# A change to a kernel

A Trainium2 kernel in Tile. Each change is traced through the code before it is run; then its result is given, and at the end why.

## The inputs

From the reference program:

~~~python
D_MODEL = 1024
BATCH = 1
SEQ = 256
DEPTH = 2
N_EVEN = (DEPTH + 1) // 2
N_ODD = DEPTH // 2
D_FF = 2816
N_MOD = 9
EPS = 1e-6
ATT_HEADS = 4
ATT_QK_DIM = 64
ATT_V_DIM = 2 * ATT_QK_DIM
QK_COLS = ATT_HEADS * 2 * ATT_QK_DIM
ATT_WIDTH = ATT_HEADS * ATT_V_DIM
Q_BLOCK = 128
POOL_WINDOWS = (2, 4, 8, 16)
POOL_GROUPS = len(POOL_WINDOWS)
POOL_WIDTH = D_MODEL // 2
POOL_GROUP_DIM = POOL_WIDTH // POOL_GROUPS
AB_IN_WIDTH = 2 * QK_COLS + ATT_WIDTH + POOL_WIDTH
MIX_WIDTH = ATT_WIDTH + POOL_WIDTH
CONV_WIDTH = D_MODEL
CONV_K = 3
DEPTH_2 = 1
ROPE_THETA = 500000.0
NORM_EPS = 1e-6
MLA_HEADS = 8
MLA_NOPE = 64
MLA_ROPE = 32
MLA_V = 64
KV_LORA = 4 * MLA_V
Q_LORA = 3 * KV_LORA
ATTN_Q_BLOCK = 128
MOBA_HEADS = 8
MOBA_HD = 64
MOBA_ROT = MOBA_HD // 4
MOBA_BLOCK = 256
MOBA_TOPK = 3
MOBA_Q_CHUNK = 32
N_GROUPS = 4
EXPERTS_PER_GROUP = 8
N_EXPERTS = N_GROUPS * EXPERTS_PER_GROUP
EXPERT_TOPK = 2
EXPERT_FF = 256
EXPERT_BLOCK = 256
IN_WIDTH = sum(IN_SPLITS)
def setup_inputs(seed=0):
    out = dict(first_inputs(seed))
    for name, value in second_inputs(seed + 1).items():
        if name != "x":
            out[name + "_2"] = value
    return out
def setup_inputs(seed=0):
    import zlib
    import numpy as np
    out = dict(_drawn_inputs(seed))
    spreads = {}
    factors = {'qk_norm_g': 3.026,
     'lambda_q1': 8.0,
     'attn_norm_2': 8.0,
     'q_norm_2': 8.0,
     'kv_norm_2': 8.0,
     'ffn_norm_2': 4.344,
     'b_router_group_2': 7.728,
     'b_router_expert_2': 8.0,
     'final_norm_2': 2.805}
    for name, (base, spread) in spreads.items():
        noise = np.random.default_rng([zlib.crc32(name.encode()), seed]).standard_normal(out[name].shape)
        drawn = base * np.exp(spread * noise) if base else spread * noise
        out[name] = jnp.asarray(drawn.astype(out[name].dtype))
    for name, factor in factors.items():
        out[name] = (out[name] * factor).astype(out[name].dtype)
    return out
~~~

## The kernel

This version passes the check below. Parts that the changes do not touch are left out, as marked.

~~~python
from contextlib import ExitStack
import concourse.bass as bass
import concourse.tile as tile
from concourse import mybir
F32 = mybir.dt.float32
F32R = mybir.dt.float32r
BF16 = mybir.dt.bfloat16
I32 = mybir.dt.int32
AF = mybir.ActivationFunctionType
ALU = mybir.AluOpType
AX = mybir.AxisListType
PSUM = bass.MemoryType.PSUM
P = 128
D = 1024
T = 256
NF = 11
EPS = 1e-6
NRAW = 3
NW = 2
NM8 = 4
CAP = 32
NEG = -1.0e30
BIG = 64.0
VEC = {}
_o = 0
for _n, _w in (("c", 8), ("norm_g", 48), ("b_ada", 144), ("gq", 1), ("gk", 1), ("subln", 1),
               ("pool_scale", 4), ("conv_w", 24), ("attn_norm", 8), ("q_norm", 6), ("kv_norm", 2),
               ("ffn_norm", 8), ("lam", 4), ("br", 36)):
    VEC[_n] = (_o, _w)
    _o += _w
NVEC = _o
CST = {}
_o = 0
for _n, _w in (("ident", 128), ("mask", 128), ("utri", 128), ("iota", 32), ("corr", 64), ("blk", 2)):
    CST[_n] = (_o, _w)
    _o += _w
NCST = _o
class K:
    def __init__(self, tc, A, out, dbg=None):
        self.tc, self.nc, self.A, self.out, self.dbg = tc, tc.nc, A, out, dbg or {}
        self.last_dma = None
    def debug(self, name, t):
        if name in self.dbg:
            self.nc.sync.dma_start(self.dbg[name], t)
    def build(self):
        with ExitStack() as ctx:
            tc = self.tc
            e = ctx.enter_context
            self.cp = e(tc.tile_pool(name="cp", bufs=1))
            self.raw = e(tc.tile_pool(name="raw", bufs=NRAW))
            self.wp = e(tc.tile_pool(name="wp", bufs=NW))
            self.rp = e(tc.tile_pool(name="rp", bufs=1))
            self.m8p = e(tc.tile_pool(name="m8p", bufs=NM8))
            self.tp = e(tc.tile_pool(name="tp", bufs=8))
            self.sp = e(tc.tile_pool(name="sp", bufs=3))
            self.pacc = e(tc.tile_pool(name="pacc", bufs=4, space=PSUM))
            self.pgu = e(tc.tile_pool(name="pgu", bufs=3, space=PSUM))
            self.pmi = e(tc.tile_pool(name="pmi", bufs=1, space=PSUM))
            self.body()
    def t1(self, dt=F32):
        return self.tp.tile([P, T], dt, tag="t1", name="t1", bufs=8)
    def t2(self, dt=F32):
        return self.tp.tile([P, 2 * T], dt, tag="t2", name="t2", bufs=4)
    def pp(self):
        return self.tp.tile([P, 768], F32, tag="pp", name="pp", bufs=2)
    def m8(self, dt=F32):
        t = self.m8p.tile([P, 8, T], dt, tag="m8", name="m8")
        return t[:, 0:4, :], t[:, 4:8, :]
    def gap_begin(self, a, b):
        nc = self.nc
        aH = self.rp.tile([P, 8, T + 2], F32R, tag="xaH", name="xaH")
        aL = self.rp.tile([P, 8, T + 2], F32R, tag="xaL", name="xaL")
        nc.scalar.copy(aH[:, :, T:T + 1], b.unsqueeze(2))
        nc.vector.tensor_tensor(aH[:, :, T + 1:T + 2], b.unsqueeze(2), aH[:, :, T:T + 1].bitcast(F32), op=ALU.subtract)
        return {"a": a, "b": b, "aH": aH, "aL": aL}
    def gap_chunk(self, n, k):
        nc = self.nc
        g = n["a"][:, k:k + 1]
        nc.scalar.activation(n["aH"][:, k, :T], self.xT[:, k, :], AF.Copy, scale=g)
        nc.vector.scalar_tensor_tensor(n["aL"][:, k, :T], self.xT[:, k, :], g, n["aH"][:, k, :T].bitcast(F32),
                                       op0=ALU.mult, op1=ALU.subtract)
    def gap_end(self, n, stat):
        ps = self.rstd_rows(stat)
        rb = self.tp.tile([P, T], F32, tag="rb", name="rb", bufs=1)
        self.nc.scalar.copy(rb, ps[:, :T])
        n["rb"] = rb
        n["h"] = self.h_tiles()
        for k in range(8):
            self.h_chunk(k, n["h"], rb, n["a"], n["b"], k >= 2)
    def pair(self, src0, src1, xH, xL, n, ready=None):
        w = [self.split(src0, 8, T), self.split(src1, 8, T)]
        pss = [self.gu(), self.acc(), self.gu(), self.acc()]
        mm = self.nc.tensor.matmul
        for k in range(8):
            if ready is not None and k % 2 == 0:
                ready(k // 2)
            for i in range(4):
                wh, wl = w[i // 2]
                c = slice((i % 2) * P, (i % 2) * P + P)
                mm(pss[i][:, :n], wh[:, k, c], xH[:, k, :n], start=(k == 0), stop=False, skip_group_check=True)
                mm(pss[i][:, :T], wh[:, k, c], xL[:, k, :T], start=False, stop=False, skip_group_check=True)
                mm(pss[i][:, :n], wl[:, k, c], xH[:, k, :n], start=False, stop=(k == 7), skip_group_check=True)
        return pss
    def gap_fin(self, n, ps):
        nc = self.nc
        col = self.small(1, tag="gc")
        nc.vector.tensor_reduce(col, ps[:, T:T + 2], AX.X, ALU.add)
        t = self.t1()
        nc.vector.tensor_tensor(t, ps[:, :T], n["rb"], op=ALU.mult)
        return t, col
    def a4(self, dt=F32):
        return self.tp.tile([P, 4, T], dt, tag="a4", name="a4", bufs=2)
    def small(self, w, dt=F32, tag="s"):
        return self.sp.tile([P, w], dt, tag=f"{tag}{w}", name=f"sm{w}")
    def acc(self):
        return self.pacc.tile([P, 512], F32, tag="acc", name="acc")
    def gu(self):
        return self.pgu.tile([P, 512], F32, tag="gu", name="gu")
    def mi(self):
        return self.pmi.tile([P, 512], F32, tag="mi", name="mi")
    def set_ring(self, raw, wsp):
        self.ring, self.ri, self.wring, self.wi = raw, 0, wsp, 0
    def slot(self):
        kind = self.ring[self.ri % len(self.ring)]
        self.ri += 1
        if kind == "m8":
            return self.m8p.tile([P, 2048], F32, tag="m8", name="raw")
        return self.raw.tile([P, 2048], F32, tag="raw", name="raw")
    def load(self, src, n=2048):
        r = self.slot()
        self.dma(r[:, :n], src)
        return r
    def dma(self, dst, src):
        d = self.nc.sync.dma_start(dst, src)
        if self.last_dma is not None:
            self.tc.add_manual_dep(d.ins, self.last_dma.name, mybir.DependencyInfo(
                mybir.DependencyClass.NoSync, mybir.DependencyReason.DATA), reason="loads in order")
        self.last_dma = d.ins
    def split(self, src, nk, n):
        r = self.load(src, nk * n)
        if self.wring[self.wi % len(self.wring)] == "mix":
            wh = self.rp.tile([P, 2048], F32R, tag="mixH", name="wh")
            wl = self.rp.tile([P, 2048], F32R, tag="mixL", name="wl")
        else:
            wh = self.wp.tile([P, 2048], F32R, tag="wh", name="wh")
            wl = self.wp.tile([P, 2048], F32R, tag="wl", name="wl")
        self.wi += 1
        w = nk * n
        self.nc.scalar.copy(wh[:, :w], r[:, :w])
        self.nc.vector.tensor_tensor(wl[:, :w], r[:, :w], wh[:, :w].bitcast(F32), op=ALU.subtract)
        v = lambda t: t[:, :w].rearrange("p (k n) -> p k n", k=nk)
        return v(wh), v(wl)
    def mm3(self, out, wh, wl, xh, xl, start, stop):
        mm = self.nc.tensor.matmul
        mm(out, wh, xh, start=start, stop=False, skip_group_check=True)
        mm(out, wh, xl, start=False, stop=False, skip_group_check=True)
        mm(out, wl, xh, start=False, stop=stop, skip_group_check=True)
    def v(self, name, i=0, n=None):
        o, w = VEC[name]
        return self.vec[:, o + i:o + i + (w - i if n is None else n)]
    def k(self, name, i=0, n=None):
        o, w = CST[name]
        return self.cst[:, o + i:o + i + (w - i if n is None else n)]
    def mod_col(self, l, i):
        return self.sp.tile([P, 8], F32, tag=f"mod{i}", name="col", bufs=2)
    def bias(self, l, i):
        o = VEC["b_ada"][0] + (l * 9 + i) * 8
        return self.vec[:, o:o + 8]
    def rows_to_col(self, ps, l, i):
        nc = self.nc
        ev = self.t1()
        nc.vector.tensor_copy(ev, ps[:, :T])
        pt = self.gu()
        for h in range(2):
            nc.tensor.transpose(pt[:, h * P:h * P + P], ev[:, h * P:h * P + P], self.ident)
        col = self.mod_col(l, i)
        src = pt[:, :T].rearrange("p (h j z) -> p h j z", h=2, j=4)[:, :, :, 0]
        nc.vector.tensor_tensor(col.rearrange("p (j h) -> p h j", h=2), src, self.bias(l, i).rearrange("p (j h) -> p h j", h=2), op=ALU.add)
        return col
    def gemv_mm(self, l, i, ps):
        nc = self.nc
        for t in range(4):
            g = self.load(self.A["w_ada"][l * 9 + i - 2, t]).rearrange("p (k n) -> p k n", k=2)
            for kk in range(2):
                k = 2 * t + kk
                for j in range(4):
                    nc.tensor.matmul(ps[32 * j:32 * j + 32, :T], self.cpad[:, k, :], g[:, kk, T * j:T * j + T],
                                     start=(k == 0), stop=(k == 7), skip_group_check=True,
                                     tile_position=(0, 32 * j))
            yield
    def gemv_pieces(self, l, i, res):
        ps = self.gu()
        yield from self.gemv_mm(l, i, ps)
        res[(l, i)] = self.rows_to_col(ps, l, i)
    def gemv_steps(self, l, i, res):
        nc = self.nc
        acc = self.tp.tile([P, 1088], F32, tag="u", name="gacc", bufs=2)[:, :D]
# ... lines 198 to 213 left out
    def first_cols(self, i, q, col):
        nc = self.nc
        g = self.load(self.A["w_ada0"][i, q]).rearrange("p (k n) -> p k n", k=8)
        ps = self.acc()
# ... lines 218 to 222 left out
        ev = self.t1()
        nc.vector.tensor_copy(ev, ps[:, :T])
        pt = self.acc()
        for h in range(2):
            nc.tensor.transpose(pt[:, h * P:h * P + P], ev[:, h * P:h * P + P], self.ident)
        o = col[:, 2 * q:2 * q + 2]
        s2 = self.small(2, tag="fc")
        nc.vector.tensor_reduce(s2, pt[:, :T].rearrange("p (h j z) -> p h j z", h=2, j=4)[:, :, :, 0], AX.X, ALU.add)
        nc.vector.tensor_tensor(o, s2, self.bias(0, i)[:, 2 * q:2 * q + 2], op=ALU.add)
    def scale_col(self, l, n, col):
        a = self.sp.tile([P, 8], F32, tag="acol", name="acol", bufs=4)
        self.nc.vector.scalar_tensor_tensor(a, col, 1.0, self.v("norm_g", (l * 3 + n) * 8, 8), op0=ALU.add, op1=ALU.mult)
        return a
    def sq_add(self, src, stat, fold=False, last=False):
        nc = self.nc
        s = self.tp.tile([P, 512], F32, tag="sq", name="sq", bufs=3)
        nc.scalar.activation(s, src, AF.Square)
        if stat and not last:
            nc.gpsimd.tensor_tensor(stat[0][0], stat[0][0], s, op=ALU.add)
        else:
            stat.append([s, 2])
        if fold:
            t = stat[0][0]
            nc.gpsimd.tensor_tensor(t[:, :T], t[:, :T], t[:, T:], op=ALU.add)
            stat[0][1] = 1
    def col_sum(self, stat):
        st = self.mi()
        pieces = [(s, h) for s, hs in stat for h in range(hs)]
        for n, (s, h) in enumerate(pieces):
            for tt in range(2):
                self.nc.tensor.matmul(st[:, tt:tt + 1], s[:, h * T + tt * P:h * T + tt * P + P], self.ones[:, :1],
                                      start=(n == 0 and tt == 0), stop=(n == len(pieces) - 1), skip_group_check=True)
        return st
    def rsqrt(self, st, n, w=2):
        nc = self.nc
        ms = self.small(w)
        nc.vector.tensor_scalar(ms, st, 1.0 / n, EPS, op0=ALU.mult, op1=ALU.add)
        r = self.small(w, tag="r")
        nc.gpsimd.tensor_tensor(r, ms, self.mhalf[:, :w], op=ALU.pow)
        return r
    def bcast(self, rcol, ps=None):
        ps = self.mi() if ps is None else ps
        for tt in range(2):
            self.nc.tensor.transpose(ps[:, tt * P:tt * P + P], rcol[:, tt:tt + 1].to_broadcast([P, P]), self.ident)
        return ps
    def h_tiles(self):
        return (self.rp.tile([P, 8, T], F32R, tag="hH", name="hH"), self.rp.tile([P, 8, T], F32R, tag="hL", name="hL"))
    def rstd_rows(self, stat):
        return self.bcast(self.rsqrt(self.col_sum(stat)[:, :2], D))
    def h_chunk(self, k, h, rb, a, b, pool=False):
        nc = self.nc
        hH, hL = h
        t, f = self.t1(), self.t1()
        (nc.gpsimd if pool else nc.vector).tensor_tensor(t, self.xT[:, k, :], rb[:, :T], op=ALU.mult)
        if k % 2 == 0:
            nc.scalar.activation(hH[:, k, :], t, AF.Identity, bias=b[:, k:k + 1], scale=a[:, k:k + 1])
            nc.vector.tensor_scalar(f, t, a[:, k:k + 1], b[:, k:k + 1], op0=ALU.mult, op1=ALU.add)
        else:
            nc.scalar.activation(f, t, AF.Identity, bias=b[:, k:k + 1], scale=a[:, k:k + 1])
            nc.scalar.copy(hH[:, k, :], f)
        nc.vector.tensor_tensor(hL[:, k, :], f, hH[:, k, :].bitcast(F32), op=ALU.subtract)
    def split_act(self, src, oH, oL):
        nc = self.nc
        nc.scalar.copy(oH, src)
        nc.vector.tensor_tensor(oL, src, oH.bitcast(F32), op=ALU.subtract)
    def add_res(self, d, srcs, g, stat, nxt=None):
        nc = self.nc
        for j in range(2):
            x = self.xT[:, 2 * d + j, :]
            if g is None:
                nc.vector.tensor_tensor(x, srcs[j], x, op=ALU.add)
            else:
                nc.vector.scalar_tensor_tensor(x, srcs[j], g[:, 2 * d + j:2 * d + j + 1], x, op0=ALU.mult, op1=ALU.add)
        self.sq_add(self.xT[:, 2 * d:2 * d + 2, :].rearrange("p a b -> p (a b)"), stat, d == 2, d == 3)
        if nxt is not None:
            for j in range(2):
                self.gap_chunk(nxt, 2 * d + j)
    def ffn(self, l, j, n, steps, count, ready=None):
        nc = self.nc
        hH, hL = n["h"]
        accs = []
        prev = None
        per = [4 * count * (i + 1) // 8 - 4 * count * i // 8 for i in range(8)]
        def down(prev, p, last):
            aH, aL = prev
            wh, wl = self.split(self.A["ffn_wd"][l, j, p], 2, D)
            if p == 0:
                accs.extend(self.acc() for _ in range(4))
            order = ([(f, d) for f in range(2) for d in range(8)] if not last
                     else [(f, d) for d in range(8) for f in range(2)])
            for f, d in order:
                self.mm3(accs[d // 2][:, (d % 2) * T:(d % 2) * T + T], wh[:, f, d * P:d * P + P], wl[:, f, d * P:d * P + P],
                         aH[:, f, :], aL[:, f, :], start=(p == 0 and f == 0 and d % 2 == 0), stop=(last and f == 1))
        for p in range(NF):
            a4 = self.a4(F32R)
            aH, aL = a4[:, 0:2, :], a4[:, 2:4, :]
            if p == 0:
                g, u = self.A["ffn_wg"][l, j, 0], self.A["ffn_wu"][l, j, 0]
                pss = self.pair(g, u, hH, hL, T, ready) if ready else self.pair(g, u, n["aH"], n["aL"], T + 2)
            else:
                gh, gl = self.split(self.A["ffn_wg"][l, j, p], 8, T)
                uh, ul = self.split(self.A["ffn_wu"][l, j, p], 8, T)
            for f in range(2):
                s, a = self.t1(), self.t1()
                if p > 0:
                    ps = self.gu()
                    c = slice(f * P, f * P + P)
                    for z, (wh, wl) in enumerate(((gh, gl), (uh, ul))):
                        for k in range(8):
                            self.mm3(ps[:, z * T:z * T + T], wh[:, k, c], wl[:, k, c], hH[:, k, :], hL[:, k, :],
                                     start=(k == 0 and z == 0), stop=(k == 7))
                    pg, pu = ps[:, :T], ps[:, T:]
                elif ready:
                    pg, pu = pss[f][:, :T], pss[2 + f][:, :T]
                if p == 0 and not ready:
                    tg, cg = self.gap_fin(n, pss[f])
                    nc.scalar.activation(s, tg, AF.Silu, bias=cg[:, 0:1])
                    tu, cu = self.gap_fin(n, pss[2 + f])
                    nc.vector.scalar_tensor_tensor(a, tu, cu[:, 0:1], s, op0=ALU.add, op1=ALU.mult)
                else:
                    nc.scalar.activation(s, pg, AF.Silu)
                    nc.vector.tensor_tensor(a, s, pu, op=ALU.mult)
                self.split_act(a, aH[:, f, :], aL[:, f, :])
            if prev is not None:
                down(prev, p - 1, False)
            prev = (aH, aL)
            if p >= 2:
                for _ in range(per[min(p - 2, len(per) - 1)]):
                    next(steps, None)
        for _ in steps:
            pass
        down(prev, NF - 1, True)
        return accs
    def ffn_res(self, accs, g, nxt):
        hg = self.sp.tile([P, 8], F32, tag="hg", name="hg", bufs=2)
        self.nc.vector.tensor_scalar(hg, g, 0.5, None, op0=ALU.mult)
        stat = []
        for d in range(4):
            self.add_res(d, (accs[d][:, :T], accs[d][:, T:]), hg, stat, nxt)
        return stat
    def proj_pieces(self, src, nk, cols, xH, xL, evac):
        wh, wl = self.split(src, nk, cols)
        ps = self.gu()
        for f in range(cols // P):
            for k in range(nk):
                self.mm3(ps[:, f * T:f * T + T], wh[:, k, f * P:f * P + P], wl[:, k, f * P:f * P + P],
                         xH[:, k, :], xL[:, k, :], start=(k == 0 and f == 0), stop=(k == nk - 1))
            if f == cols // P - 1:
                evac(ps)
            yield
    def proj(self, src, nk, cols, xH, xL):
        got = []
        for _ in self.proj_pieces(src, nk, cols, xH, xL, got.append):
            pass
        return got[0]
    def tok_pieces(self, src, nk, cols, xH, xL, evac):
        wh, wl = self.split(src, nk, cols)
        ps = self.gu()
        for tt in range(2):
            c = slice(tt * P, tt * P + P)
            for k in range(nk):
                self.mm3(ps[:, tt * cols:tt * cols + cols], xH[:, k, c], xL[:, k, c], wh[:, k, :], wl[:, k, :],
                         start=(k == 0 and tt == 0), stop=(k == nk - 1))
            if tt == 1:
                evac(ps)
            yield
    def proj_tok(self, src, nk, cols, xH, xL):
        got = []
        for _ in self.tok_pieces(src, nk, cols, xH, xL, got.append):
            pass
        return got[0]
    def outproj(self, name, nk, xH, xL, g, order=None, nxt=None):
        order = list(range(nk)) if order is None else order
        stat = []
        for d in range(4):
            wh, wl = self.split(self.A[name][d], nk, T)
            pss = []
            for f in range(2):
                ps = self.acc()
                for i, k in enumerate(order):
                    self.mm3(ps[:, :T], wh[:, k, f * P:f * P + P], wl[:, k, f * P:f * P + P],
                             xH[:, k, :], xL[:, k, :], start=(i == 0), stop=(i == nk - 1))
                pss.append(ps[:, :T])
            self.add_res(d, pss, g, stat, nxt)
        return stat
    def mixer0(self, n, filler, steps, res):
        nc, A = self.nc, self.A
        hH, hL = n["h"]
        (qg, kr), (vt, sq0), (sq1, dT), (oS, osq) = self.m8(), self.m8(), self.m8(), self.m8()
        sq = (sq0, sq1)
        st = self.mi()
        gqk = self.small(1)
        nc.vector.tensor_tensor(gqk, self.v("gq"), self.v("gk"), op=ALU.mult)
        pss = self.pair(A["w_in_ab"][0], A["w_in_ab"][1], n["aH"], n["aL"], T + 2)
        for i in range(4):
            t, c = self.gap_fin(n, pss[i])
            nc.vector.tensor_scalar(qg[:, i, :], t, c[:, 0:1], gqk[:, 0:1], op0=ALU.add, op1=ALU.mult)
            nc.scalar.activation(sq0[:, i, :], t, AF.Square, bias=c[:, 0:1])
        next(steps, None)
        for i in range(2):
            ps = self.proj(A["w_in_ab"][2 + i], 8, T, hH, hL)
            self.wring, self.wi = ["w"], 0
            nc.vector.tensor_copy(kr[:, 2 * i:2 * i + 2, :].rearrange("p a b -> p (a b)"), ps)
            nc.scalar.activation(sq1[:, 2 * i:2 * i + 2, :].rearrange("p a b -> p (a b)"), ps, AF.Square)
            next(steps, None)
        rs = []
        for qk in range(2):
            for tt in range(2):
                for hd in range(4):
                    o = qk * 16 + tt * 8 + hd * 2
                    nc.tensor.matmul(st[:, o:o + 2], sq[qk][:, hd, tt * P:tt * P + P], self.k("blk"),
                                     start=True, stop=True, skip_group_check=True)
            rs.append(self.rsqrt(st[:, qk * 16:qk * 16 + 16], 64, 16))
        for _ in steps:
            pass
        def v_evac(i):
            def f(ps):
                nc.scalar.copy(vt.rearrange("p (t a) b -> p t (a b)", t=2)[:, :, i * T:i * T + T],
                               ps.rearrange("p (t b) -> p t b", t=2))
            return f
# ... lines 443 to 455 left out
        for tt in range(2):
# ... lines 457 to 463 left out
        uT = self.tp.tile([P, 4, 272], F32, tag="u", name="uT", bufs=2)
        nc.gpsimd.memset(uT[:, :, 0:16], 0.0)
        mixH = self.rp.tile([P, 8, T], F32R, tag="mixH", name="mixH")
        mixL = self.rp.tile([P, 8, T], F32R, tag="mixL", name="mixL")
# ... lines 468 to 470 left out
        def u_evac(i):
            def f(ps):
                nc.scalar.copy(uT[:, 2 * i:2 * i + 2, 16:], ps.rearrange("p (a b) -> p a b", a=2))
            return f
        def pool(g):
            cur = uT[:, g, :]
            for i in range(g + 1):
                s = 1 << i
                nx = self.t2()[:, :272]
                nc.gpsimd.memset(nx[:, 0:16], 0.0)
                nc.vector.tensor_tensor(nx[:, 16:], cur[:, 16:], cur[:, 16 - s:272 - s], op=ALU.add)
                cur = nx
            nc.vector.tensor_tensor(cur[:, 16:32], cur[:, 16:32], self.k("corr", g * 16, 16), op=ALU.mult)
            nc.vector.scalar_tensor_tensor(dT[:, g, :], cur[:, 16:], 1.0 / (2 << g), uT[:, g, 16:], op0=ALU.mult, op1=ALU.subtract)
        def pool_mm(g):
            ps = self.gu()
            nc.tensor.matmul(ps[:, :T], pw[:, g * P:g * P + P], dT[:, g, :], start=True, stop=True)
            sc = self.v("pool_scale", g, 1)
            nc.scalar.activation(mixH[:, 4 + g, :], ps[:, :T], AF.Copy, scale=sc)
            nc.vector.scalar_tensor_tensor(mixL[:, 4 + g, :], ps[:, :T], sc, mixH[:, 4 + g, :].bitcast(F32),
                                           op0=ALU.mult, op1=ALU.subtract)
        def pools():
            for g in range(4):
                pool(g)
                pool_mm(g)
            yield
# ... lines 497 to 557 left out
        def chain(*gs):
            for g in gs:
                yield from g
# ... lines 561 to 568 left out
    def pipeline(heads, fill):
        live, todo = [], list(heads)
        while live or todo:
            if todo:
                live.append(todo.pop(0))
            live = [h for h in live if next(h, "end") != "end"]
            next(fill, None)
    def mixer1(self, n, steps):
        nc, A = self.nc, self.A
        hH, hL = n["h"]
        o = VEC["conv_w"][0]
        for d in range(4):
            cs = self.t2()
            if d == 0:
                pss = self.pair(A["w_in_c"][4], A["w_in_c"][8], n["aH"], n["aL"], T + 2)
            else:
                pc = self.proj(A["w_in_c"][4 + d], 8, T, hH, hL)
                nc.scalar.copy(cs, pc)
                next(steps, None)
                px = self.proj(A["w_in_c"][8 + d], 8, T, hH, hL)
            next(steps, None)
            vp = self.pp()[:, :516].rearrange("p (a b) -> p a b", a=2)
            nc.gpsimd.memset(vp[:, :, 0:2], 0.0)
            if d == 0:
                for a in range(2):
                    tc_, cc = self.gap_fin(n, pss[a])
                    tx, cx = self.gap_fin(n, pss[2 + a])
                    nc.scalar.activation(cs[:, a * T:a * T + T], tc_, AF.Identity, bias=cc[:, 0:1])
                    nc.vector.scalar_tensor_tensor(vp[:, a, 2:], tx, cx[:, 0:1], cs[:, a * T:a * T + T], op0=ALU.add, op1=ALU.mult)
            else:
                nc.vector.tensor_tensor(vp[:, :, 2:], cs.rearrange("p (a b) -> p a b", a=2), px.rearrange("p (a b) -> p a b", a=2), op=ALU.mult)
            ys = []
            for a in range(2):
                k = 2 * d + a
                w = [self.vec[:, o + j * 8 + k:o + j * 8 + k + 1] for j in range(3)]
                y = self.t1()
                nc.scalar.activation(y, vp[:, a, 0:T], AF.Copy, scale=w[0])
                nc.vector.scalar_tensor_tensor(y, vp[:, a, 1:T + 1], w[1], y, op0=ALU.mult, op1=ALU.add)
                nc.vector.scalar_tensor_tensor(y, vp[:, a, 2:T + 2], w[2], y, op0=ALU.mult, op1=ALU.add)
                ys.append(y)
            pb = self.proj(A["w_in_c"][d], 8, T, hH, hL)
            if d == 0:
                self.wring, self.wi = ["w"], 0
                mixH = self.rp.tile([P, 8, T], F32R, tag="mixH", name="mixH")
                mixL = self.rp.tile([P, 8, T], F32R, tag="mixL", name="mixL")
            for a in range(2):
                nc.vector.tensor_tensor(ys[a], ys[a], pb[:, a * T:a * T + T], op=ALU.mult)
                self.split_act(ys[a], mixH[:, 2 * d + a, :], mixL[:, 2 * d + a, :])
            next(steps, None)
        for _ in steps:
            pass
        return mixH, mixL
# ... lines 621 to 624 left out
        for tt in range(2):
# ... lines 626 to 630 left out
        for tt in range(2):
# ... lines 632 to 640 left out
        for tt in range(2):
# ... lines 642 to 644 left out
        ri = self.small(2, tag="ri")
        nc.vector.reciprocal(ri, sm)
        for tt in range(2):
# ... lines 648 to 667 left out
    def block2(self, stat):
        nc, A = self.nc, self.A
        hH, hL = self.h_tiles()
# ... lines 671 to 675 left out
        rope = self.raw.tile([P, 2048], F32, tag="raw", name="rope")
# ... lines 677 to 681 left out
        rb = self.tp.tile([P, T], F32, tag="rb", name="rb", bufs=1)
# ... lines 683 to 685 left out
        cqH = self.rp.tile([P, 8, T], F32R, tag="mixH", name="cqH")
        cqL = self.rp.tile([P, 8, T], F32R, tag="mixL", name="cqL")
        def comp(i, norm, H, L, sq):
            ps = self.proj(A["w_in"][i], 8, T, hH, hL)
            for a in range(2):
                g = self.v(norm[0], norm[1] + a, 1)
                nc.scalar.activation(H[:, a, :], ps[:, a * T:a * T + T], AF.Copy, scale=g)
                nc.vector.scalar_tensor_tensor(L[:, a, :], ps[:, a * T:a * T + T], g, H[:, a, :].bitcast(F32), op0=ALU.mult, op1=ALU.subtract)
            self.sq_add(ps, sq)
        def comb(sq, n):
            st = self.col_sum(sq)
            ms = self.small(2)
            r2 = self.small(2, tag="r2")
            nc.vector.tensor_tensor(r2, rcol, rcol, op=ALU.mult)
            nc.vector.scalar_tensor_tensor(ms, st[:, :2], 1.0 / n, r2, op0=ALU.mult, op1=ALU.mult)
            nc.vector.tensor_scalar(ms, ms, EPS, None, op0=ALU.add)
            r = self.small(2, tag="r")
            nc.gpsimd.tensor_tensor(r, ms, self.mhalf[:, :2], op=ALU.pow)
            c = self.sp.tile([P, 2], F32, tag=f"comb{n}", name="comb", bufs=1)
            nc.vector.tensor_tensor(c, r, rcol, op=ALU.mult)
            return c
# ... lines 707 to 709 left out
        def moba(i):
            dst = qb if i < 2 else kb
            ps = self.proj(A["w_in"][4 + i], 8, T, hH, hL)
            x = self.t2()
            nc.scalar.copy(x, ps)
            for a in range(2):
                xa = x[:, a * T:a * T + T]
                s = self.t1()
                nc.vector.stream_shuffle(s, xa, m8)
                nc.vector.tensor_tensor(xa, xa, rt[:, 2, :], op=ALU.mult)
                nc.vector.tensor_tensor(s, s, rt[:, 3, :], op=ALU.mult)
                nc.vector.tensor_tensor(dst[:, 2 * (i % 2) + a, :], xa, s, op=ALU.add)
        sq = []
# ... lines 723 to 732 left out
        ps = self.gu()
# ... lines 734 to 741 left out
        krope = self.tp.tile([P, T], F32, tag="krope", name="krope", bufs=1)
# ... lines 743 to 748 left out
        rk = self.tp.tile([P, T], F32, tag="rk", name="rk", bufs=1)
# ... lines 750 to 754 left out
            def f(ps):
                if i < 2:
                    for a in range(2):
                        for z in range(2):
                            nc.scalar.copy(Q[i][0:64, 2 * a + z, :], ps[64 * z:64 * z + 64, a * T:a * T + T])
                    return
                for a in range(2):
                    x = self.t1()
                    nc.scalar.copy(x, ps[:, a * T:a * T + T])
                    s = self.t1()
                    nc.vector.stream_shuffle(s, x, m16)
                    nc.vector.tensor_tensor(x, x, rt[:, 0, :], op=ALU.mult)
                    nc.vector.tensor_tensor(s, s, rt[:, 1, :], op=ALU.mult)
                    for j in range(4):
                        nc.vector.tensor_tensor(Q[a][64:96, j, :], x[32 * j:32 * j + 32], s[32 * j:32 * j + 32], op=ALU.add)
# ... lines 770 to 793 left out
        def gate_evac(z, i, j):
            def f(pg):
                if i == 0 and j == 0:
                    gt.extend(self.m8())
                nc.vector.tensor_tensor(gt[2 * z + i][:, 2 * j:2 * j + 2, :], pg.rearrange("p (a b) -> p a b", a=2),
                                        rb.unsqueeze(1).to_broadcast([P, 2, T]), op=ALU.mult)
            return f
        def chain():
            for i in range(3):
                yield from self.proj_pieces(A["w_uq"][i], 6, T, cqH, cqL, q_evac(i))
            yield from kv()
            for z in range(2):
                for i in range(2):
                    for j in range(2):
                        yield from self.proj_pieces(A["w_in"][10 + 4 * z + 2 * i + j], 8, T, hH, hL, gate_evac(z, i, j))
        ox = [self.rp.tile([P, 8, T + 2], F32R, tag=t, name="o") for t in ("xaH", "xaL")]
# ... lines 810 to 824 left out
        mH = self.rp.tile([P, 8, T], F32R, tag="mixH", name="mH")
        mL = self.rp.tile([P, 8, T], F32R, tag="mixL", name="mL")
# ... lines 827 to 847 left out
    def first_index(self, val, mx, n, shape, iota):
        nc = self.nc
        eq = self.sp.tile([P] + shape, F32, tag=f"eq{n}", name="eq", bufs=2)
        nc.vector.tensor_tensor(eq, val, mx.to_broadcast([P] + shape), op=ALU.is_equal)
        c = self.sp.tile([P] + shape, F32, tag=f"cd{n}", name="cd", bufs=2)
        nc.vector.scalar_tensor_tensor(c, eq, -BIG, iota, op0=ALU.mult, op1=ALU.add)
        ix = self.sp.tile([P, 2, 1], F32, tag="ix", name="ix", bufs=2)
        nc.vector.tensor_reduce(ix, c, AX.X, ALU.min)
        oh = self.sp.tile([P] + shape, F32, tag=f"oh{n}", name="oh", bufs=2)
        nc.vector.tensor_tensor(oh, c, ix.to_broadcast([P] + shape), op=ALU.is_equal)
        return oh
    def moe(self, stat):
        nc, tc, A = self.nc, self.tc, self.A
        wr = self.tp.tile([P, 8, 36], F32, tag="wr", name="wr", bufs=1)
        nc.sync.dma_start(wr.rearrange("p a b -> p (a b)"), A["w_router"])
        fbY = self.m8p.tile([P, 2048], F32, tag="m8", name="fbY")
# ... lines 864 to 869 left out
        def fetch(upto):
            while state["n"] < min(upto, len(order)):
# ... lines 872 to 876 left out
                if kind == "raw":
                    t = self.raw.tile([P, 2048], F32, tag="raw", name="ex")
                elif kind == "m8":
                    t = self.m8p.tile([P, 2048], F32, tag="m8", name="ex")
                elif kind in ("wh", "wl"):
                    t = self.wp.tile([P, 2048], F32, tag=kind, name="ex")
                else:
                    t = self.rp.tile([P, 2048], F32, tag=kind, name="ex")
                self.dma(t, src)
                self.exq[(g, i)] = t
                state["n"] += 1
        fetch(len(kinds))
        o = VEC["ffn_norm"][0]
        xtok = self.rp.tile([P, 2, D], F32, tag="mixH", name="xtok")
        xres = self.rp.tile([P, 2, D], F32, tag="mixL", name="xres")
        lg = self.mi()
        for k in range(8):
            y = self.t1()
            nc.scalar.activation(y, self.xT[:, k, :], AF.Copy, scale=self.vec[:, o + k:o + k + 1])
            for tt in range(2):
                nc.tensor.matmul(lg[:, tt * 36:tt * 36 + 36], y[:, tt * P:tt * P + P], wr[:, k, :],
                                 start=(k == 0 and tt == 0), stop=(k == 7), skip_group_check=True)
        lgs = self.sp.tile([P, 72], F32, tag="lgs", name="lgs", bufs=1)
        nc.vector.tensor_copy(lgs, lg[:, :72])
        rcol = self.rsqrt(self.col_sum(stat)[:, :2], D)
        L = self.sp.tile([P, 2, 36], F32, tag="L", name="L", bufs=1)
        for tt in range(2):
# ... lines 904 to 912 left out
        G, E = L[:, :, 0:4], L[:, :, 4:36]
        st = lambda w, tag, b=1: self.sp.tile([P, 2, w], F32, tag=tag, name=tag, bufs=b)
# ... lines 915 to 923 left out
        em = self.sp.tile([P, 2, 8, 4], F32, tag="em", name="em", bufs=1)
        for tt in range(2):
# ... lines 926 to 953 left out
        SEL, W = st(32, "SEL"), st(32, "W")
        for tt in range(2):
# ... lines 956 to 959 left out
        selb = self.sp.tile([P, 2, 32], BF16, tag="selb", name="selb", bufs=1)
# ... lines 961 to 980 left out
        accs = [self.acc() for _ in range(4)]
        def prep(g):
            R = self.t2()
# ... lines 984 to 987 left out
            SR = R[:, T:]
            SW = self.t1()
# ... lines 990 to 1048 left out
        for tt in range(2):
# ... lines 1050 to 1062 left out
    def overflow(self, mxi, rank, W, rcol, xres):
        nc, tc, A = self.nc, self.tc, self.A
        n = nc.values_load(mxi[0:1, 0:1], min_val=0, max_val=T, skip_runtime_bounds_check_because="a count of tokens")
        with tc.If(n > CAP):
            wov = self.sp.tile([P, 2, 32], F32, tag="wov", name="wov", bufs=1)
# ... lines 1068 to 1074 left out
            for ex in range(32):
# ... lines 1076 to 1078 left out
                for z, nm in enumerate(("w_exp_gate", "w_exp_up")):
                    w = self.rp.tile([P, 8, T], F32, tag="hL", name="ow")
# ... lines 1081 to 1090 left out
                w = self.rp.tile([P, 8, T], F32, tag="hL", name="ow").rearrange("p a b -> p (a b)")
# ... lines 1092 to 1102 left out
    def body(self):
        nc, A = self.nc, self.A
        self.vec = self.cp.tile([P, NVEC], F32, name="vec")
        self.cst = self.cp.tile([P, NCST], F32, name="cst")
        nc.sync.dma_start(self.vec, A["vecs"])
        nc.sync.dma_start(self.cst, A["cst"])
        self.xT = self.cp.tile([P, 8, T], F32, name="xT")
        nc.sync.dma_start(self.xT.rearrange("p a b -> p (a b)"), A["x"])
        self.ident = self.k("ident")
        self.ones = self.cp.tile([P, P], F32, name="ones")
        nc.vector.memset(self.ones, 1.0)
        self.mhalf = self.cp.tile([P, 32], F32, name="mhalf")
        nc.vector.memset(self.mhalf, -0.5)
        bt = self.cp.tile([P, 4, P], BF16, name="bt")
# ... lines 1117 to 1119 left out
        self.cpad = self.cp.tile([P, 8, 32], F32, name="cpad")
        nc.vector.memset(self.cpad, 0.0)
        nc.scalar.activation(self.cpad[:, :, 0], self.v("c"), AF.Silu)
        ffn_ring = (["raw"] * NRAW + ["m8"] * NM8, ["w", "w", "mix"])
        self.set_ring(*ffn_ring)
        stat = []
# ... lines 1126 to 1128 left out
        a0 = self.sp.tile([P, 8], F32, tag="acol", name="acol", bufs=4)
        rb = self.rstd_rows(stat)
        h = self.h_tiles()
        def ready(q):
            for i in (1, 0):
                self.first_cols(i, q, m[(0, i)])
            c = slice(2 * q, 2 * q + 2)
            nc.vector.scalar_tensor_tensor(a0[:, c], m[(0, 1)][:, c], 1.0, self.v("norm_g", 2 * q, 2), op0=ALU.add, op1=ALU.mult)
            for k in (2 * q, 2 * q + 1):
                self.h_chunk(k, h, rb, a0, m[(0, 0)])
        def steps(*ids):
            for i in ids:
                yield from self.gemv_steps(*i, m)
        plan = [[(0, 2), (0, 3), (0, 4), (0, 5)], [], [(0, 8), (1, 0), (1, 1), (1, 2)],
                [(1, 3), (1, 4), (1, 5), (1, 6)], [], [(1, 8)]]
        begin = lambda l, i: self.gap_begin(self.scale_col(l, i, m[(l, 3 * i + 1)]), m[(l, 3 * i)])
        n = {"h": h}
        for l in range(2):
            accs = self.ffn(l, 0, n, steps(*plan[3 * l]), len(plan[3 * l]), ready if l == 0 else None)
            if l == 0:
                self.set_ring(["raw"], ["w", "w", "mix"])
            n = begin(l, 1)
            self.gap_end(n, self.ffn_res(accs, m[(l, 2)], n))
            self.debug(f"x{l}a", self.xT)
            if l == 1:
                self.set_ring(*ffn_ring)
            if l == 0:
                mh, ml = self.mixer0(n, [(0, 7)], self.gemv_pieces(0, 6, m), m)
            else:
                mh, ml = self.mixer1(n, self.gemv_pieces(1, 7, m))
            n = begin(l, 2)
            self.gap_end(n, self.outproj("w_out_c" if l else "w_out_ab", 8, mh, ml, m[(l, 5)],
                                         None if l else [0, 1, 2, 3, 4, 5, 6, 7], n))
            self.debug(f"x{l}b", self.xT)
            self.set_ring(*ffn_ring)
            accs = self.ffn(l, 1, n, steps(*plan[3 * l + 2]), len(plan[3 * l + 2]))
            n = begin(1, 0) if l == 0 else None
            stat = self.ffn_res(accs, m[(l, 8)], n)
            if l == 0:
                self.gap_end(n, stat)
            self.debug(f"x{l}c", self.xT)
        self.set_ring(["raw"], ["w"])
        stat = self.block2(stat)
        self.debug("x2", self.xT)
        self.moe(stat)
def _layout(i):
    import numpy as np
    f = np.float32
    def kp(w):
        w = np.asarray(w)
        s = w.shape
        return np.swapaxes(w.reshape(s[:-2] + (s[-2] // P, P, s[-1])), -3, -2)
    def grans(w, n):
        w = kp(w)
        k = w.shape[1]
        return w.reshape(P, k, -1, n).transpose(2, 0, 1, 3).reshape(-1, P, k * n)
    def cols(v):
        v = np.asarray(v)
        return v.reshape(-1, P).T
# ... lines 1188 to 1223 left out
    def put(n, a):
        b, w = VEC[n]
        vec[:a.shape[0], b:b + w] = a
# ... lines 1227 to 1243 left out
    cst = np.zeros((P, NCST), f)
    def putc(n, a):
        b, w = CST[n]
        cst[:, b:b + w] = a
    r = np.arange(P)
    putc("ident", (r[:, None] == r[None, :]).astype(f))
    putc("mask", np.where(r[None, :] > r[:, None], f(NEG), f(0)))
    putc("utri", (r[:, None] < r[None, :]).astype(f))
    putc("iota", np.broadcast_to(np.arange(32, dtype=f), (P, 32)))
    corr = np.stack([f(w) / np.minimum(np.arange(16) + 1, w).astype(f) for w in (2, 4, 8, 16)])
    putc("corr", np.broadcast_to(corr.reshape(-1), (P, 64)))
    putc("blk", np.stack([r < 64, r >= 64], 1).astype(f))
    o["cst"] = cst
    def tables(rot):
        half = rot // 2
        inv = np.power(f(500000.0), -np.arange(half, dtype=f) / f(half)).astype(f)
        ang = np.arange(T, dtype=f)[:, None] * inv[None, :]
        return np.cos(ang).astype(f).T, np.sin(ang).astype(f).T
    c, s = tables(32)
    C1, S1 = np.tile(np.concatenate([c, c]), (4, 1)), np.tile(np.concatenate([-s, s]), (4, 1))
    c, s = tables(16)
    C2 = np.tile(np.concatenate([c, c, np.ones((48, T), f)]), (2, 1))
    S2 = np.tile(np.concatenate([-s, s, np.zeros((48, T), f)]), (2, 1))
    o["rope"] = np.concatenate([C1, S1, C2, S2], 1)
    return {k: np.ascontiguousarray(a) for k, a in o.items()}
def kernel(**inputs):
# ... lines 1270 to 1274 left out
    arrays, A = {}, {}
    for name, a in _layout(inputs).items():
        arrays[f"in_{name}_dram"] = a
        A[name] = nc.dram_tensor(f"in_{name}_dram", a.shape, _mybir.dt.from_np(a.dtype), kind="ExternalInput").ap()
    out = nc.dram_tensor("out_0_dram", (T, D), F32, kind="ExternalOutput").ap()
# ... lines 1280 to 1284 left out
~~~

## The check

Each version is built for the chip and then run in the instruction-level simulator with its race detector on. The run must end, and the outputs must be finite and agree with the reference within bounds. A version can fail by a data race, a semaphore race, a deadlock, NaN or inf, wrong values, a read of memory that it has not written, or a refusal by the build. The simulator fills memory that was never written with NaN and refuses most reads of bytes that still belong to an earlier tile. Tile gives a tile its slot at its first write; tiles of one tag take their slots in the order in which the code first writes them, while other ready work may be reordered; a deadlock over slots is found when the kernel is built. The race detector takes semaphore waits and drains, with what follows from them, as order. Queue order serves between TensorE's matmuls and transposes, except in the row-tile case below; on another engine it does not order a compute instruction's write after an earlier compute instruction's read, whatever the distance. It also counts as data races, when nothing orders them, two engines on one PSUM bank and 32-partition quadrant, reads included; two matmuls from different row tiles of one tiling mode into one bank and quadrant; and two Pool instructions in which different Q7 cores both read or both write the same 16 partitions, the cores being counted from each operand's start partition. A wait on an engine's compute instruction covers its earlier compute instructions. Most reads of SBUF or PSUM bytes last written under another tensor's name are refused, padding included.

## Change 1, to the kernel above

~~~diff
--- before.py
+++ after.py
@@ -31,7 +31,7 @@
 NVEC = _o
 CST = {}
 _o = 0
-for _n, _w in (("ident", 128), ("mask", 128), ("utri", 128), ("iota", 32), ("corr", 64), ("blk", 2)):
+for _n, _w in (("ident", 128), ("mask", 128), ("utri", 128), ("iota", 32), ("corr", 64), ("blk", 2), ("first", 1)):
     CST[_n] = (_o, _w)
     _o += _w
 NCST = _o
@@ -39,6 +39,7 @@
     def __init__(self, tc, A, out, dbg=None):
         self.tc, self.nc, self.A, self.out, self.dbg = tc, tc.nc, A, out, dbg or {}
         self.last_dma = None
+        self.ring = self.wring = None
     def debug(self, name, t):
         if name in self.dbg:
             self.nc.sync.dma_start(self.dbg[name], t)
@@ -79,8 +80,10 @@
         nc.scalar.activation(n["aH"][:, k, :T], self.xT[:, k, :], AF.Copy, scale=g)
         nc.vector.scalar_tensor_tensor(n["aL"][:, k, :T], self.xT[:, k, :], g, n["aH"][:, k, :T].bitcast(F32),
                                        op0=ALU.mult, op1=ALU.subtract)
-    def gap_end(self, n, stat):
-        ps = self.rstd_rows(stat)
+    def gap_pair(self, src0, src1, n):
+        return self.pair(src0, src1, n["aH"], n["aL"], T + 2, lambda q: self.gap_end(n) if q == 3 else None)
+    def gap_end(self, n):
+        ps = self.rstd_rows(n["stat"])
         rb = self.tp.tile([P, T], F32, tag="rb", name="rb", bufs=1)
         self.nc.scalar.copy(rb, ps[:, :T])
         n["rb"] = rb
@@ -119,7 +122,10 @@
     def mi(self):
         return self.pmi.tile([P, 512], F32, tag="mi", name="mi")
     def set_ring(self, raw, wsp):
-        self.ring, self.ri, self.wring, self.wi = raw, 0, wsp, 0
+        if raw != self.ring:
+            self.ring, self.ri = raw, 0
+        if wsp != self.wring:
+            self.wring, self.wi = wsp, 0
     def slot(self):
         kind = self.ring[self.ri % len(self.ring)]
         self.ri += 1
@@ -233,26 +239,30 @@
         a = self.sp.tile([P, 8], F32, tag="acol", name="acol", bufs=4)
         self.nc.vector.scalar_tensor_tensor(a, col, 1.0, self.v("norm_g", (l * 3 + n) * 8, 8), op0=ALU.add, op1=ALU.mult)
         return a
-    def sq_add(self, src, stat, fold=False, last=False):
-        nc = self.nc
-        s = self.tp.tile([P, 512], F32, tag="sq", name="sq", bufs=3)
-        nc.scalar.activation(s, src, AF.Square)
-        if stat and not last:
-            nc.gpsimd.tensor_tensor(stat[0][0], stat[0][0], s, op=ALU.add)
-        else:
-            stat.append([s, 2])
-        if fold:
-            t = stat[0][0]
-            nc.gpsimd.tensor_tensor(t[:, :T], t[:, :T], t[:, T:], op=ALU.add)
-            stat[0][1] = 1
+    def sq_add(self, src, stat):
+        s = self.tp.tile([P, 512], F32, tag="sq", name="sq", bufs=4)
+        self.nc.scalar.activation(s, src, AF.Square)
+        stat.append(s)
+        if len(stat) == 2:
+            self.sq_sum(stat, 0, 4)
+    def sq_sum(self, stat, lo, hi):
+        if lo == 0:
+            self.st = self.mi()
+        for n in range(lo, hi):
+            j = n % 4
+            self.nc.tensor.matmul(self.st[32 * j:32 * j + 32, :T], self.ones[:, :32], stat[n // 2][:, (n % 2) * T:(n % 2) * T + T],
+                                  start=(n < 4), stop=True, skip_group_check=True, tile_position=(0, 32 * j))
     def col_sum(self, stat):
-        st = self.mi()
-        pieces = [(s, h) for s, hs in stat for h in range(hs)]
-        for n, (s, h) in enumerate(pieces):
-            for tt in range(2):
-                self.nc.tensor.matmul(st[:, tt:tt + 1], s[:, h * T + tt * P:h * T + tt * P + P], self.ones[:, :1],
-                                      start=(n == 0 and tt == 0), stop=(n == len(pieces) - 1), skip_group_check=True)
-        return st
+        n = 2 * len(stat)
+        self.sq_sum(stat, 4 if n > 2 else 0, n)
+        rows = 32 * min(n, 4)
+        ev = self.t1()
+        self.nc.vector.tensor_copy(ev[:rows], self.st[:rows, :T])
+        cs = self.mi()
+        for tt in range(2):
+            self.nc.tensor.matmul(cs[:, tt:tt + 1], ev[:rows, tt * P:tt * P + P], self.k("first")[:rows],
+                                  start=(tt == 0), stop=True, skip_group_check=True)
+        return cs
     def rsqrt(self, st, n, w=2):
         nc = self.nc
         ms = self.small(w)
@@ -293,13 +303,12 @@
                 nc.vector.tensor_tensor(x, srcs[j], x, op=ALU.add)
             else:
                 nc.vector.scalar_tensor_tensor(x, srcs[j], g[:, 2 * d + j:2 * d + j + 1], x, op0=ALU.mult, op1=ALU.add)
-        self.sq_add(self.xT[:, 2 * d:2 * d + 2, :].rearrange("p a b -> p (a b)"), stat, d == 2, d == 3)
+        self.sq_add(self.xT[:, 2 * d:2 * d + 2, :].rearrange("p a b -> p (a b)"), stat)
         if nxt is not None:
             for j in range(2):
                 self.gap_chunk(nxt, 2 * d + j)
     def ffn(self, l, j, n, steps, count, ready=None):
         nc = self.nc
-        hH, hL = n["h"]
         accs = []
         prev = None
         per = [4 * count * (i + 1) // 8 - 4 * count * i // 8 for i in range(8)]
@@ -318,7 +327,8 @@
             aH, aL = a4[:, 0:2, :], a4[:, 2:4, :]
             if p == 0:
                 g, u = self.A["ffn_wg"][l, j, 0], self.A["ffn_wu"][l, j, 0]
-                pss = self.pair(g, u, hH, hL, T, ready) if ready else self.pair(g, u, n["aH"], n["aL"], T + 2)
+                pss = self.pair(g, u, *n["h"], T, ready) if ready else self.gap_pair(g, u, n)
+                hH, hL = n["h"]
             else:
                 gh, gl = self.split(self.A["ffn_wg"][l, j, p], 8, T)
                 uh, ul = self.split(self.A["ffn_wu"][l, j, p], 8, T)
@@ -407,13 +417,12 @@
         return stat
     def mixer0(self, n, filler, steps, res):
         nc, A = self.nc, self.A
-        hH, hL = n["h"]
         (qg, kr), (vt, sq0), (sq1, dT), (oS, osq) = self.m8(), self.m8(), self.m8(), self.m8()
         sq = (sq0, sq1)
-        st = self.mi()
         gqk = self.small(1)
         nc.vector.tensor_tensor(gqk, self.v("gq"), self.v("gk"), op=ALU.mult)
-        pss = self.pair(A["w_in_ab"][0], A["w_in_ab"][1], n["aH"], n["aL"], T + 2)
+        pss = self.gap_pair(A["w_in_ab"][0], A["w_in_ab"][1], n)
+        hH, hL = n["h"]
         for i in range(4):
             t, c = self.gap_fin(n, pss[i])
             nc.vector.tensor_scalar(qg[:, i, :], t, c[:, 0:1], gqk[:, 0:1], op0=ALU.add, op1=ALU.mult)
@@ -421,11 +430,12 @@
         next(steps, None)
         for i in range(2):
             ps = self.proj(A["w_in_ab"][2 + i], 8, T, hH, hL)
-            self.wring, self.wi = ["w"], 0
+            self.set_ring(self.ring, ["w"])
             nc.vector.tensor_copy(kr[:, 2 * i:2 * i + 2, :].rearrange("p a b -> p (a b)"), ps)
             nc.scalar.activation(sq1[:, 2 * i:2 * i + 2, :].rearrange("p a b -> p (a b)"), ps, AF.Square)
             next(steps, None)
         rs = []
+        st = self.mi()
         for qk in range(2):
             for tt in range(2):
                 for hd in range(4):
@@ -575,12 +585,12 @@
             next(fill, None)
     def mixer1(self, n, steps):
         nc, A = self.nc, self.A
-        hH, hL = n["h"]
         o = VEC["conv_w"][0]
         for d in range(4):
             cs = self.t2()
             if d == 0:
-                pss = self.pair(A["w_in_c"][4], A["w_in_c"][8], n["aH"], n["aL"], T + 2)
+                pss = self.gap_pair(A["w_in_c"][4], A["w_in_c"][8], n)
+                hH, hL = n["h"]
             else:
                 pc = self.proj(A["w_in_c"][4 + d], 8, T, hH, hL)
                 nc.scalar.copy(cs, pc)
@@ -608,7 +618,7 @@
                 ys.append(y)
             pb = self.proj(A["w_in_c"][d], 8, T, hH, hL)
             if d == 0:
-                self.wring, self.wi = ["w"], 0
+                self.set_ring(self.ring, ["w"])
                 mixH = self.rp.tile([P, 8, T], F32R, tag="mixH", name="mixH")
                 mixL = self.rp.tile([P, 8, T], F32R, tag="mixL", name="mixL")
             for a in range(2):
@@ -1146,28 +1156,25 @@
         for l in range(2):
             accs = self.ffn(l, 0, n, steps(*plan[3 * l]), len(plan[3 * l]), ready if l == 0 else None)
             if l == 0:
-                self.set_ring(["raw"], ["w", "w", "mix"])
+                self.set_ring(["raw"] * NRAW, ffn_ring[1])
             n = begin(l, 1)
-            self.gap_end(n, self.ffn_res(accs, m[(l, 2)], n))
+            n["stat"] = self.ffn_res(accs, m[(l, 2)], n)
             self.debug(f"x{l}a", self.xT)
-            if l == 1:
-                self.set_ring(*ffn_ring)
             if l == 0:
                 mh, ml = self.mixer0(n, [(0, 7)], self.gemv_pieces(0, 6, m), m)
             else:
                 mh, ml = self.mixer1(n, self.gemv_pieces(1, 7, m))
             n = begin(l, 2)
-            self.gap_end(n, self.outproj("w_out_c" if l else "w_out_ab", 8, mh, ml, m[(l, 5)],
-                                         None if l else [0, 1, 2, 3, 4, 5, 6, 7], n))
+            n["stat"] = self.outproj("w_out_c" if l else "w_out_ab", 8, mh, ml, m[(l, 5)],
+                                     None if l else [0, 1, 2, 3, 4, 5, 6, 7], n)
             self.debug(f"x{l}b", self.xT)
             self.set_ring(*ffn_ring)
             accs = self.ffn(l, 1, n, steps(*plan[3 * l + 2]), len(plan[3 * l + 2]))
-            n = begin(1, 0) if l == 0 else None
-            stat = self.ffn_res(accs, m[(l, 8)], n)
-            if l == 0:
-                self.gap_end(n, stat)
+            n = begin(1, 0) if l == 0 else {}
+            n["stat"] = self.ffn_res(accs, m[(l, 8)], n if l == 0 else None)
             self.debug(f"x{l}c", self.xT)
-        self.set_ring(["raw"], ["w"])
+        stat = n["stat"]
+        self.set_ring(["raw"] * NRAW, ["w"])
         stat = self.block2(stat)
         self.debug("x2", self.xT)
         self.moe(stat)
@@ -1253,6 +1260,7 @@
     corr = np.stack([f(w) / np.minimum(np.arange(16) + 1, w).astype(f) for w in (2, 4, 8, 16)])
     putc("corr", np.broadcast_to(corr.reshape(-1), (P, 64)))
     putc("blk", np.stack([r < 64, r >= 64], 1).astype(f))
+    putc("first", (r % 32 == 0).astype(f)[:, None])
     o["cst"] = cst
     def tables(rot):
         half = rot // 2
~~~

### Trace

1. Hunks in diff order.
- CST gains "first", one column. NCST rises by 1, so tile `cst` grows by 4 bytes per partition.
- `__init__` sets `ring` and `wring` to None.
- `gap_pair` is new. `gap_end` now takes `n` and runs inside `pair`, when `ready(3)` is called.
- `set_ring` resets an index only if that list differs.
- `sq_add`, `sq_sum`, `col_sum`: squares go to TensorE into `self.st`, a tile of pool `pmi` (tag "mi", bufs=1). It is opened at the second `sq_add`. `col_sum` finishes the sums, copies them to a `t1` tile `ev`, and takes a second "mi" tile `cs`. Tag "sq" goes to 4 buffers.
- `add_res` drops the fold and last arguments.
- `ffn`, `mixer0` and `mixer1` read `n["h"]` after the pair. In `mixer0` `st = self.mi()` moves down.
- `body`: `n["stat"]` carries the sums, and the ring settings change.
- `_layout`: `putc("first", ...)`.

2. New constant. `putc("first", (r % 32 == 0)...[:, None])` gives [128, 1], which fits width 1 in `cst[:, b:b + w]`. It is loaded with the rest of `A["cst"]`. `self.k("first")[:rows]` reads those bytes under the name `cst`.

3. Are the `sq_sum` values right? Take n = 0..7.
- j = n % 4 puts the output at partitions 32j..32j+31, with `tile_position=(0, 32 * j)` agreeing with the output's start.
- Stationary `ones[:, :32]` is [128, 32] and moving is [128, 256], so each of the 32 rows holds the column sum.
- n = 0..3 have start=True. By the Trainium skill's PSUM page, a `first_mm` clears the bank only on the quadrants it writes, so the four do not disturb each other.
- n = 4..7 have start=False, find the bits set and add.
- All use row tile 0, so no two row tiles meet in one bank.

4. `col_sum`. For 4 tiles n = 8, `sq_sum(stat, 4, 8)`, rows = 128. For 3 tiles n = 6, `sq_sum(stat, 4, 6)`, rows = 128. For 1 tile n = 2, `sq_sum(stat, 0, 2)`, rows = 64, and only written rows are read. The product with "first" picks rows 0, 32, 64 and 96 once each, so it adds the four partial sums. Column tt=1 is written with start=False after tt=0 cleared the bank's bits, so it overwrites. The arithmetic holds.

5. Slot life of `self.st` on the gap path. It is first written at d=1 in `ffn_res` or `outproj`, and last read by `tensor_copy(ev[:rows], self.st[:rows, :T])` inside `gap_end`. Does any "mi" tile get written between? In `mixer0` the old early `st = self.mi()` is now after the pair and both projections. `ffn` calls `next(steps, None)` only from p >= 2. `gemv_pieces` uses `gu`. In `pair`, only `gu` and `acc` appear. Then st, `cs` and the `bcast` tile follow one another, each read before the next is written. No cycle appears in these printed lines.

6. `gap_end` within `pair`. At k = 6, `ready(3)` runs `rstd_rows`, then eight `h_chunk` calls. These read `xT`, `rb`, `a` and `b`, all written by then. The matmuls of `pair` read `aH` and `aL`, written by `gap_begin` and `gap_chunk`. `gap_fin` reads `n["rb"]` after `pair` returns. `h_chunk` takes `t1` tiles in pairs, with readers that need no PSUM of the pair. `hH, hL = n["h"]` comes after the assignment. Closed.

7. `set_ring` without a reset. Going into `mixer0` the weight ring may be at another phase, so a "mix" split may fall elsewhere among the pair and the first projection. `self.set_ring(self.ring, ["w"])` runs before `mixH` is made, so those "mix" tiles have all their readers in earlier code. The m8 kinds are absent from `["raw"] * NRAW`, so the four `m8()` tiles of `mixer0` are not contended by loads.

8. "sq" buffers. Four tiles live at once with bufs=4. s0 and s1 are read early; s2 and s3 wait for `col_sum`. No ninth holder appears in the sums printed.

9. The remaining consumer of a stat is `moe(stat)`, which the diff leaves alone. Is another "mi" tile written between the opening of st and its copy? `stat` returns from `block2`, whose closing lines are left out. The residual over the 8 chunks goes through `sq_add`, whose `if len(stat) == 2: self.sq_sum(stat, 0, 4)` opens st during `block2`. In `moe`, `lg = self.mi()` and its matmuls come first, and `self.col_sum(stat)` only later. With `pmi` bufs=1, the first `lg` matmul needs st released. That needs the `ev` copy.

10. Can the `ev` copy be scheduled ahead of `lg`? Ready work may be reordered, and n = 4..7 of `sq_sum` read s2 and s3 only, so they can go ahead. The copy itself needs a slot for `ev = self.t1()`. The tag "t1" has bufs=8. The loop `for k in range(8): y = self.t1()` writes y0..y7 before it in code order, so they take all eight slots: k=0 the first, k=3 the fourth, k=7 the eighth. `ev` is the ninth and needs y0 released.

11. When is y0 released? Its readers are `nc.tensor.matmul(lg[:, tt * 36:...], y[...], wr[:, k, :], ...)`, tt = 0 and 1, both writing `lg`. So: `ev` waits on y0, y0 on the `lg` matmul, `lg` on st, and st on the copy into `ev`. `ev` cannot be written before y7, since tiles of one tag are first written in code order. Before the change, `col_sum` took its "mi" tile only after `lg`, and used no `t1`, so this ring did not exist.

12. Could the left-out lines break the ring? Lines of `moe` between `lg` and `col_sum` are printed in full. A release of st before `moe` would need a `col_sum` on this stat in `block2`, and `moe` calls `col_sum(stat)` itself, which reads `self.st` again. Only a stat of fewer than two tiles would avoid the early opening, and eight chunks of `xT` at two per `sq_add` give four.

13. Weighing. The sums, quadrants and gap path hold. The cycle in `moe` over one "mi" slot and eight "t1" slots is met on every schedule, and slot deadlocks are found at build, before any data runs. The forecast is a deadlock.

Verdict before the run: it deadlocks (chance of passing: 4 in 100).

### Result

The version deadlocked.

~~~text
DeadlockException: Deadlock detected!
Tile mi_13720 (needed by I-13723, InstMatmult from kernel.py::907) is waiting for a slot of tag 'mi' (without tag= or offset=, a tile's tag is its name) of pool 'pmi' (bufs=1); all of that tag's slots are held by mi_13563.
Tile t1_13759 (needed by I-13760, InstTensorCopy from kernel.py::260) is waiting for a slot of tag 't1' (without tag= or offset=, a tile's tag is its name) of pool 'tp' (bufs=8); all of that tag's slots are held by t1_13721, t1_13725, t1_13729, t1_13733, t1_13737, t1_13741, t1_13745, t1_13749.
Tile ex_16162 (needed by I-16163, InstDMACopy from kernel.py::140) is waiting for a slot of tag 'raw' of pool 'raw' (bufs=3); all of that tag's slots are held by ex_13692, ex_13694, ex_13696.
If the tiles on a line above must be live at the same time, raise bufs= for their tag or give some of them another tag.
  line 1288, in kernel: with _tile.TileContext(nc) as tc:
~~~

## Trying a fix

Steps 9 to 11 found this fault: mi_13563 is st, mi_13720 is `lg`, and t1_13759 is `ev` behind y0 to y7. A repair must end st's life before `lg`; moving the `rcol` line does that without another PSUM bank.

~~~diff
--- before.py
+++ after.py
@@ -900,4 +900,5 @@
         xtok = self.rp.tile([P, 2, D], F32, tag="mixH", name="xtok")
         xres = self.rp.tile([P, 2, D], F32, tag="mixL", name="xres")
+        rcol = self.rsqrt(self.col_sum(stat)[:, :2], D)
         lg = self.mi()
         for k in range(8):
@@ -909,5 +910,4 @@
         lgs = self.sp.tile([P, 72], F32, tag="lgs", name="lgs", bufs=1)
         nc.vector.tensor_copy(lgs, lg[:, :72])
-        rcol = self.rsqrt(self.col_sum(stat)[:, :2], D)
         L = self.sp.tile([P, 2, 36], F32, tag="L", name="L", bufs=1)
         for tt in range(2):
~~~

The "mi" order becomes st, `cs`, `lg`; `ev` takes its "t1" slot before y0, and `rsqrt` reads `cs` before `lg` is written. No count grows, and `rcol` keeps its tag and place among the "r2" tiles, since the loop takes none. The "raw" wait of ex_16162 should clear once routing runs. What remains is a fault in left-out lines, or in values that the build stop hid; the sums were recounted and hold. Chance of passing: 87 in 100.

The patched version passed the check.

The pass confirms that `lg` can follow `cs` in the one "mi" slot, and that the "raw" wait clears once this cycle is gone; the patched version was not run on a chip. The patch cures the fault and keeps the change. It orders the `lg` matmuls after the sums, which the kernel before the change did not. A tag of its own for `ev` would also break the cycle, untested here. The try's "must" is too strict: `lg` could instead be taken from another PSUM tag, and st could then outlive its first write. That mi_13563 is st rests on left-out lines of `block2`.

## Why change 1 failed

The deciding rule, settled in the check's own text, is that tiles of one tag are first written in code order, so `ev` cannot go ahead of the y tiles, though other ready work may be reordered. In the kernel before the change, `col_sum` opened its 'mi' tile only after `lgs` was copied, and used no `t1`.

On a chip. The build stops while the instructions are being ordered, so no program exists and nothing reaches a chip.

The trace in hindsight. Steps 9 to 11 decided it.

Step 8 miscounts: "No ninth holder appears". Tag "sq" has 4 buffers, so the fifth holder is the one to look for.

Step 9's "The residual over the 8 chunks goes through `sq_add`", and step 12's four tiles, rested on left-out lines of `block2`; that the 'mi' slot is held when `lg` waits agrees with the early opening. Step 9 also calls `moe(stat)` the remaining consumer of a stat, but `block2(stat)` is handed one too, and its `comb` calls `col_sum` on stats of its own; the verdict does not rest on that sentence.

The patched version, which differs from the failing one only in where `rcol` is computed, settles the open doubts of steps 3 to 7 for the simulator.

To carry over. When a change makes a tile live longer, in SBUF or PSUM, list every later tile of its tag that the code writes before its last read, and count them against the tag's slots. Check also whether that read's own output tile queues behind tiles which only those later users release.
